# A change to a kernel

A Trainium2 kernel in raw Bass. Each change is traced through the code before it is run; then its result is given, and at the end why.

## The inputs

From the reference program:

~~~python
D_MODEL = 1024
BATCH = 1
SEQ = 256
DEPTH = 1
MEM_LEN = 256
EPS = 1e-6
MLA_HEADS = 8
Q_LORA = 384
KV_LORA = 256
D_NOPE = 64
D_ROPE = 32
D_QK = D_NOPE + D_ROPE
D_V = 64
MLA_WIDTH = MLA_HEADS * D_V
ROPE_THETA = 10000.0
Q_BLOCK = 128
SSM_GROUPS = 32
SSM_GROUP_CH = 16
SSM_WIDTH = SSM_GROUPS * SSM_GROUP_CH
SSM_STATE = 64
DT_MIN = 1e-3
DT_MAX = 1e-1
X_HEADS = 4
X_HEAD_DIM = 128
X_WIDTH = X_HEADS * X_HEAD_DIM
N_BRANCH = 3
D_FF = 2816
CONV_WIDTH = 3
IN_WIDTH = Q_LORA + KV_LORA + D_ROPE + SSM_WIDTH + X_WIDTH + N_BRANCH * D_MODEL
DEPTH_2 = 2
SB_HEADS = 4
SB_HEAD_DIM = 64
RET_HEADS = 4
RET_QK_DIM = 64
RET_V_DIM = 128
RET_CHUNK = 128
ROPE_BASE = 10000.0
POOL_GROUPS = 4
POOL_GROUP_DIM = 64
POOL_WINDOWS = (2, 4, 8, 16)
N_BRANCHES = 3
SB_W = SB_HEADS * SB_HEAD_DIM
RET_QK_W = RET_HEADS * RET_QK_DIM
RET_V_W = RET_HEADS * RET_V_DIM
POOL_W = POOL_GROUPS * POOL_GROUP_DIM
D_IN = SB_W * 3 + RET_QK_W * 2 + RET_V_W * 2 + POOL_W + N_BRANCHES * D_MODEL
def setup_inputs(seed=0):
    out = dict(first_inputs(seed))
    for name, value in second_inputs(seed + 1).items():
        if name != "x":
            out[name + "_2"] = value
    return out
def setup_inputs(seed=0):
    import zlib
    import numpy as np
    out = dict(_drawn_inputs(seed))
    spreads = {}
    factors = {'norm_mix_g': 6.448,
     'q_a_norm_g': 8.0,
     'kv_a_norm_g': 8.0,
     'q_norm_g': 8.0,
     'k_norm_g': 8.0,
     'ssm_lambda_re': 200.0,
     'ssm_b_re': 3.172,
     'ssm_b_im': 3.131,
     'ssm_c_re': 3.191,
     'ssm_c_im': 3.179,
     'b_glu': 49.483,
     'mem_norm_g': 8.0,
     'xq_norm_g': 8.0,
     'xk_norm_g': 8.0,
     'b_gate': 8.0,
     'norm_ffn_g': 2.826,
     'conv_b': 5.977,
     'g_ffn1_2': 5.147,
     'g_mix_2': 2.924,
     'pool_scale_2': 15.953,
     'g_ffn2_2': 19.612,
     'g_final_2': 23.158}
    for name, (base, spread) in spreads.items():
        noise = np.random.default_rng([zlib.crc32(name.encode()), seed]).standard_normal(out[name].shape)
        drawn = base * np.exp(spread * noise) if base else spread * noise
        out[name] = __import__('jax').numpy.asarray(drawn.astype(out[name].dtype))
    for name, factor in factors.items():
        out[name] = (out[name] * factor).astype(out[name].dtype)
    return out
~~~

## The kernel

This version passes the check below. Parts that the changes do not touch are left out, as marked.

~~~python
from contextlib import ExitStack
import numpy as np
import concourse.bass as bass
from concourse import mybir
F32 = mybir.dt.float32
FR = mybir.dt.float32r
I32 = mybir.dt.int32
ALU = mybir.AluOpType
ACT = mybir.ActivationFunctionType
AX = mybir.AxisListType
P = 128
TOK = 256
T = TOK // P
D = 1024
KD = D // P
EPS = 1e-6
H_MLA, DQK, DNOPE, DROPE, DV = 8, 96, 64, 32, 64
# ... lines 18 to 20 left out
GROUPS, GCH, NST = 32, 16, 64
ST = GROUPS * NST // P
DFF = 2816
NF = DFF // P
NI = NF // 2
LAYERS = 2
# ... lines 27 to 29 left out
UW = 2048
RING = 3
SPLIT = 4
# ... lines 33 to 39 left out
TWO_PI = 2.0 * np.pi
HALF_LOW = float(np.nextafter(np.float32(0.5), np.float32(0)))
PI_LOW = float(np.nextafter(np.float32(np.pi), np.float32(0)))
def _cody_waite():
# ... lines 44 to 47 left out
    b = cut(TWO_PI - a, 11)
    return a, b, float(np.float32(TWO_PI - a - b))
# ... lines 50 to 62 stand in the diff
               ("strict", 3 * P)):
    C2[_n] = (_at, _w)
# ... lines 65 to 68 left out
for _n, _w in (("g_ffn1", KD), ("g_mix", KD), ("g_ffn2", KD), ("pool_scale", 2), ("w_pool", 2 * P)):
# ... lines 70 to 90 left out
    def place(self, name, l=None):
# ... lines 92 to 101 left out
def make_plan():
# ... lines 103 to 107 left out
    def small(name, place, layer):
        plan.add(name, place, layer)
    def norm(tag, layer):
        for c in range(KD // 2):
            small(f"{tag}T{c}", None, layer)
# ... lines 113 to 123 left out
        for n, (name, place) in enumerate(names):
# ... lines 125 to 164 left out
    for u in range(U_MIX1):
        for j in UNITS1[u]:
            if mix_job(j, None, ("f0", None)):
                pass
            elif j in ("kv", "qa"):
# ... lines 170 to 182 stand in the diff
            small(j, place, None)
        if u == 6:
# ... lines 185 to 209 left out
        _, per, at = self.loops.pop()
        assert self.n - at == per, f"{self.eng}: {self.n - at} steps in a turn, not {per}"
        self.n = at + per * turns
def build_program(nc, ws, c1_d, c2_d, lc_d, bc_d, x_d, mem_d, pos_d, gfin_d, out_d):
    plan = make_plan()
    with ExitStack() as ctx:
# ... lines 216 to 218 left out
        def S(name):
            if name not in sems:
                sems[name] = ctx.enter_context(nc.semaphore(name))
            return sems[name]
        raw = sb("raw", [P, RING, UW])
        whi = sb("whi", [P, SPLIT, UW], FR)
        wlo = sb("wlo", [P, SPLIT, UW], FR)
        h_both = sb("h_both", [P, KD, 2, TOK], FR)
        h_hi, h_lo = h_both[:, :, 0, :], h_both[:, :, 1, :]
        b_hi = sb("b_hi", [P, KD, TOK], FR)
        b_lo = sb("b_lo", [P, KD, TOK], FR)
        x = sb("x_rows", [P, T, D])
        c1 = sb("c1", [P, NC1])
        lc = sb("lc", [P, NLC])
        sm = sb("sm", [P, 1008])
        pos = sb("pos", [P, T], I32)
# ... lines 235 to 239 left out
        big = ctx.enter_context(nc.psum_tensor("big", [P, 4, 512], F32))
        bigf = big[:, :, :].rearrange("p a b -> p (a b)")
        def norm_bank(first, c):
            return big[:, c, :] if first else pb[f"p{c}"][:, :]
        def area(at, n):
            return ar[:, at:at + n]
        XS, MG, GT, R, W = 0, 2048, 4096, 8192, 12288
        xs = area(XS, 2048).rearrange("p (t d) -> p t d", t=T)
        merged = area(MG, 2048).rearrange("p (m t) -> p m t", m=KD)
        junk_act, junk_act2, junk_dve = area(MG, 1024), area(MG + 1024, 512), area(MG + 1536, 512)
# ... lines 250 to 254 left out
        def col(name, k=0, n=1):
            a, _ = C1[name]
            return c1[:, a + k:a + k + n]
        ident, ones, causal = (c1[:, C1[n][0]:C1[n][0] + C1[n][1]] for n in ("ident", "ones", "causal"))
# ... lines 259 to 266 left out
        def small(n):
            a = smt[0]
            smt[0] += n
# ... lines 270 to 275 stand in the diff
        theta, rope_c, rope_s = ang[:, 0:ST], cos48[:, ST:], sin48[:, ST:]
        dt_, mag = small(ST), small(ST)
        tA, tB, tC, tD = small(ST), small(ST), small(ST), small(ST)
        f_re, f_im = small(ST), small(ST)
        turn_step, half_pi = small(ST), small(1)
# ... lines 281 to 283 left out
        gxx, gqk = small(1), small(1)
        hb = small(3 * KD + 4)
# ... lines 286 to 288 left out
        mq, mk, rq_, rk_, mkr, qsc = small(16), small(16), small(16), small(16), small(2), small(16)
# ... lines 290 to 292 left out
        E_c = area(W, ST * P).rearrange("p (j t) -> p j t", j=ST)
        E_s = area(W + ST * P, ST * P).rearrange("p (j t) -> p j t", j=ST)
# ... lines 295 to 302 left out
        e_turn, e_near = (area(GT + 2048 * i, 2048).rearrange("p (j t) -> p j t", j=ST) for i in range(2))
        kt_x = area(R, 1024).rearrange("p (h t) -> p h t", h=XH)
        v_x = area(R + 1024, 1024).rearrange("p (t n) -> p t n", t=T)
        q_x = area(R + 2048, 1024).rearrange("p (h t) -> p h t", h=XH)
        u_fm = area(R + 3072, 1024).rearrange("p (b t) -> p b t", b=4)
        k_x = area(MG, 1024).rearrange("p (t n) -> p t n", t=T)
# ... lines 309 to 338 left out
        def job_done(eng, name, l=None):
            eng.wait_ge(S("pe_done"), plan.done(name, l))
        def place_read(eng, name, l=None):
            wait(eng, plan.place(name, l) + "_read", plan.use(name, l) + 1)
        def place_free(eng, name, l=None):
            wait(eng, plan.place(name, l) + "_read", plan.use(name, l))
        def read_sem(name, l=None):
            return S(plan.place(name, l) + "_read")
        def bank(name, l=None):
            return pb[plan.place(name, l)]
# ... lines 349 to 352 left out
        def splits(n):
            return n * KD if n <= 2 else (2 * n - 2) * KD
# ... lines 355 to 366 stand in the diff
                for r in range(RING):
                    sp.wait_ge(S("split_done"), i * RING + (r + 1))
                    sp.dma_start(raw[:, r, :], ws[i * RING + (RING + r)]).then_inc(S(f"raw_in{r}"), 16)
            for u in range(RING + turns * RING, U_ALL):
                sp.wait_ge(S("split_done"), u - RING + 1)
                sp.dma_start(raw[:, u % RING, :], ws[u]).then_inc(S(f"raw_in{u % RING}"), 16)
            for n, t in enumerate((1, 0)):
                sp.wait_ge(S("out_ready"), n + 1)
                sp.dma_start(out_d[t], xs[:, t, :]).then_inc(S("out_sent"), 16)
            sp.wait_ge(S("out_sent"), 16 * T)
            for r in range(RING):
                sp.wait_ge(S(f"raw_in{r}"), 16 * len(range(r, U_ALL, RING)))
# ... lines 379 to 393 left out
        def split_dve(dve, s, l=None):
# ... lines 395 to 397 left out
            dve.wait_ge(S("hi_done"), u + 1)
            dve.tensor_tensor(wlo[:, slot(u), :], raw[:, u % RING, :], whi[:, slot(u), :].bitcast(F32), ALU.subtract)\
               .then_inc(S("split_done"), 1)
        @block.gpsimd
        def _(pool):
# ... lines 403 to 407 left out
            def rsqrt(dst, src, n, ready, v, done):
# ... lines 409 to 417 stand in the diff
                r = slot(u)
                pool.wait_ge(S("split_done"), u + 1)
                nc.gpsimd.dma_start(wlo[:, r, :], ws[u], accum_op=ALU.add).then_inc(S(f"lo_in{r}"), 16)
# ... lines 421 to 446 left out
        def _(pe):
            def mm3(out, s, m, start, stop):
                pe.matmul(out, s[0], m[0], start=start, stop=False)
                pe.matmul(out, s[0], m[1], start=False, stop=False)
                return pe.matmul(out, s[1], m[0], start=False, stop=stop)
            def w(k, l, a, n):
                r = slot(unit(k, l))
                return whi[:, r, a:a + n], wlo[:, r, a:a + n]
            def hk(k, lo=0, n=TOK):
                return h_hi[:, k, lo:lo + n], h_lo[:, k, lo:lo + n]
            def bk(k, lo=0, n=TOK):
                return b_hi[:, k, lo:lo + n], b_lo[:, k, lo:lo + n]
            def bk_from(k0):
                return lambda k, lo=0, n=TOK: bk(k0 + k, lo, n)
            def unit_in(k, l=None):
# ... lines 462 to 466 left out
                pe.wait_ge(S("split_done"), u + 1)
            def fin(ins):
                ins.then_inc(S("pe_done"), 1)
            def norm_T(n, first=False):
                def turn(t, ks):
                    for k in ks:
                        at = (k % 2) * TOK + t * P
# ... lines 474 to 486 stand in the diff
                    last = pe.transpose(bank_of(j), xs[:, t, j * P:(j + 1) * P], ident)
# ... lines 488 to 507 stand in the diff
                unit_in(k, l)
                place_free(pe, name, l)
                b = bank(name, l)
                fm(k, l, b[:, 0:TOK], hk, KD, 0, n)
                fin(fm(k, l, b[:, TOK:], hk, KD, 1))
# ... lines 513 to 570 left out
            def ffn(k0, l, tag, n, after):
# ... lines 572 to 578 left out
                def up(k, par, i):
                    unit_in(k, l)
# ... lines 581 to 595 stand in the diff
                        pe.wait_ge(S("h_lo"), splits(n) + ((1 - t) * KD + kk + 1))
                        for par in range(2):
                            for half in range(2):
                                out = pairs[:, 2 * par + half, :].rearrange("p (a t) -> p a t", a=2)
                                pe.matmul(out[:, :, t * P:(t + 1) * P], w(k0 + par, l, (half * KD + kk) * P, P)[0],
                                          h_both[:, kk, :, t * P:(t + 1) * P], start=t == 1 and kk == 0, stop=False)
                def first_low(k, par):
                    unit_in(k, l)
                    for half in range(2):
                        for kk in range(KD):
                            last = pe.matmul(pairs[:, 2 * par + half, 0:TOK], w(k, l, (half * KD + kk) * P, P)[1],
                                             h_hi[:, kk, :], start=False, stop=kk == KD - 1)
                    fin(last)
# ... lines 609 to 653 left out
                if after is not None:
# ... lines 655 to 661 stand in the diff
                for a in range(2):
# ... lines 663 to 676 left out
            def s5_out(j):
# ... lines 678 to 682 left out
                s = s5_p[j % 2]
# ... lines 684 to 690 stand in the diff
                        last = pe.transpose(big[:, h // 2, (h % 2) * TOK + t * P:(h % 2) * TOK + (t + 1) * P],
                                            k_x[:, t, h * XD:(h + 1) * XD], ident)
# ... lines 693 to 767 left out
            def m_out(g):
# ... lines 769 to 771 left out
                for h in range(4):
                    a = (4 * g + h) * DV
                    last = pv_product(pb["p3"][64 * (h % 2):64 * (h % 2) + 64, (h // 2) * TOK:(h // 2 + 1) * TOK],
                                      V_m[:, 0, a:a + DV], V_m[:, 1, a:a + DV], PT[:, h, :])
# ... lines 776 to 782 stand in the diff
                    place_free(pe, "c2")
                    fm(u, None, bank("c2")[:, 0:TOK], hk, KD, 0)
# ... lines 785 to 821 left out
                elif u == 26:
                    pe.wait_ge(S("y_lo"), 4)
                    branch(u, None, names, bk, 4)
# ... lines 825 to 839 stand in the diff
                if u == 10:
# ... lines 841 to 862 left out
            for l in range(LAYERS):
# ... lines 864 to 974 left out
                ffn(U_FFN + U_MIX2, l, "f2", l * 3 + 5, l * 3 + 6 if l + 1 < LAYERS else None)
# ... lines 976 to 998 stand in the diff
                copy(dst, bank(name, l)[:, :] if src is None else src, scale).then_inc(read_sem(name, l), 1)
            def gate(name, first, l=None, bias=None):
                job_done(act, name, l)
                b = bank(name, l)
                if bias is None:
                    act.activation(gates[:, first:first + 2, :], b[:, :].rearrange("p (a t) -> p a t", a=2), ACT.Tanh,
                                   scale=0.5).then_inc(read_sem(name, l), 1)
# ... lines 1006 to 1032 left out
            def ffn(k0, l, tag, conv=False, last=False):
# ... lines 1034 to 1055 left out
                if last:
                    return
# ... lines 1058 to 1079 stand in the diff
            for u in range(U_MIX1):
                name = UNITS1[u][0]
                if u < U_MIX1 - 1:
                    split_act(act, u)
                if u in (8, 9, 10):
                    job_done(act, name)
                    for c in range(2 if u < 10 else 1):
# ... lines 1087 to 1090 left out
                        copy(b_hi[:, kk, :], src, g).then_inc(S("c_hi"), 1)
# ... lines 1092 to 1108 left out
                if u == 26:
                    for j in range(2):
                        job_done(act, f"gl{j}")
                        for c in range(2):
                            m = 2 * j + c
                            ins = act.activation(sg_s[:, m, :], bank(f"gl{j}")[:, c * TOK:(c + 1) * TOK], ACT.Tanh,
                                                 scale=0.5, bias=hb[:, 3 * KD + m:3 * KD + m + 1])
                        ins.then_inc(read_sem(f"gl{j}"), 1)
# ... lines 1117 to 1139 stand in the diff
                    copy(kt2[:, 0, :], big[:, 0, :], gxx[:, 0:1])
                    copy(kt2[:, 1, :], big[:, 1, :], gxx[:, 0:1]).then_inc(read_sem("kT"), 1)
                if u in (4, 5):
                    h = 2 * (u - 4)
                    job_done(act, name)
# ... lines 1145 to 1150 stand in the diff
                    job_done(act, "xs")
                    act.wait_ge(S("x_neg"), 1)
                    act.wait_ge(S("E_ready"), 1)
                    for a in range(8):
                        ins = act.activation(p_x[:, a, :], bigf[:, a * TOK:(a + 1) * TOK], ACT.Exp,
                                             scale=xscl[:, a:a + 1], bias=xneg[:, a:a + 1],
                                             accum_out=xsum[:, a:a + 1])
                    ins.then_inc(read_sem("xs"), 1)
                if u == 10:
                    job_done(act, "xo")
                    copy(x_y, bigf[:, 0:1024]).then_inc(read_sem("xo"), 1)
                if u == 9:
                    job_done(act, "xp")
                    copy(pT_x, bigf).then_inc(read_sem("xp"), 1)
# ... lines 1165 to 1221 left out
            def squares(n, t, a, w, acc):
                return act.activation(junk_act[:, a:a + w], x[:, t, a:a + w], ACT.Square, scale=D ** -0.5,
                                      accum_out=ss[:, acc:acc + 1])
            def norm(n, tag, gain, last, last_l, split, l=None):
                act.wait_ge(S("x_t1a"), n - 1)
                squares(n, 1, 0, 512, 0)
                act.wait_ge(S("x_t1"), n - 1)
                squares(n, 1, 512, 512, 3).then_inc(S("sq_t1"), 1)
                def high(j, t, src):
                    copy(h_hi[:, j, t * P:(t + 1) * P], src, gain(j)).then_inc(S("h_hi"), 1)
                if tag is not None:
                    for j in range(KD):
                        if j % 4 == 0:
                            job_done(act, f"{tag}U{j // 4}", l)
                        high(j, 1, big[:, 2 + j // 4, (j % 4) * P:(j % 4 + 1) * P])
                act.wait_ge(S("x_t0"), n - 1)
                squares(n, 0, 0, 512, 1)
                place_read(act, last, last_l)
# ... lines 1240 to 1246 stand in the diff
                        job_done(act, f"{tag}T{j // 2}", l)
                    high(j, 0, big[:, j // 2, (j % 2) * P:(j % 2 + 1) * P])
                split_act(act, split, last_l)
            def layer_constants(l):
                act.wait_ge(S("h_lo"), splits(l * 3 + 3))
# ... lines 1252 to 1325 left out
        def _(dve):
            step = Steps(dve, S("dve_step"))
            f_c4 = area(GT + 1024, 1024).rearrange("p (a b t) -> p a b t", a=2, b=2)
            def tt(out, a, b, op):
                return dve.tensor_tensor(out, a, b, op)
            def ts(out, a, s1, op0, s2=None, op1=None):
                if op1 is None:
                    return dve.tensor_scalar(out, a, s1, None, op0)
                return dve.tensor_scalar(out, a, s1, s2, op0, op1)
            def stt(out, a, s, b, op0, op1):
# ... lines 1336 to 1359 stand in the diff
                    xx = x[:, t, nh * 512:(nh + 1) * 512]
                    return stt(xx, big[:, 2 * t + nh, :], scale, xx, ALU.mult, ALU.add)
                def lows(t, ks):
                    for j in ks:
# ... lines 1364 to 1367 left out
                        dve.wait_ge(S("h_hi"), splits(n) + ready)
                        stt(h_lo[:, j, t * P:(t + 1) * P], src, gain(j), h_hi[:, j, t * P:(t + 1) * P].bitcast(F32),
                            ALU.mult, ALU.subtract).then_inc(S("h_lo"), 1)
                job_done(dve, name + "t1a", l)
# ... lines 1372 to 1381 stand in the diff
                add(0, 0).then_inc(S("x_t0"), 1)
                if gain is not None:
                    lows(1, range(4))
                job_done(dve, name, l)
# ... lines 1386 to 1395 stand in the diff
                job_done(dve, name, l)
                g = gates[:, first + 2 * j:first + 2 * j + 2, :].rearrange("p a t -> p (a t)")
                acc = merged[:, 2 * j:2 * j + 2, :].rearrange("p a t -> p (a t)")
                dst = acc if start else tmp
                stt(dst, g, 1.0, bank(name, l)[:, :], ALU.add, ALU.mult).then_inc(read_sem(name, l), 1)
# ... lines 1401 to 1403 left out
                ins = tt(acc, acc, tmp, ALU.add)
                if last:
                    ins.then_inc(S("merged"), 1)
# ... lines 1407 to 1413 left out
            def ffn(k0, l, tag, scale, conv=False, last=False):
# ... lines 1415 to 1463 left out
                if last:
# ... lines 1465 to 1474 stand in the diff
            def s5_factors():
                dve.wait_ge(S("trig"), 2)
                dve.wait_ge(S("mag"), 1)
# ... lines 1478 to 1490 left out
            def s5_b_tiles():
# ... lines 1492 to 1495 left out
                for out, (a, b), op in ((0, (fr3, fi3), ALU.subtract), (1, (fi3, fr3), ALU.add)):
                    tt(btmp[:, 0], br, a, ALU.mult)
                    step(tt(btmp[:, 1], bi, b, ALU.mult))
                    for g in range(2):
                        s = slice(64 * g, 64 * g + 64)
                        ins = tt(bbd[s, out, :, GCH * g:GCH * (g + 1)], btmp[s, 0], btmp[s, 1], op)
# ... lines 1502 to 1511 left out
            def s5_b_in():
                job_done(dve, "bT")
                step(dve.tensor_copy(s5c[:, 0:512], big[:, 0, :]))
                dve.tensor_copy(s5c[:, 512:1024], big[:, 1, :]).then_inc(read_sem("bT"), 1)
                place_read(dve, "bT")
# ... lines 1517 to 1534 stand in the diff
                    col("inv_freq", 0, DROPE // 2).unsqueeze(1).to_broadcast([P, T, DROPE // 2]),
                    posf.unsqueeze(2).to_broadcast([P, T, DROPE // 2]), ALU.mult))
# ... lines 1537 to 1544 left out
            step(ts(tri_m, tri_w, float(np.float32(np.pi)), ALU.is_gt, -float(np.float32(TWO_PI)), ALU.mult))
# ... lines 1546 to 1561 stand in the diff
                    dve.wait_ge(S("E_ready"), 1)
# ... lines 1563 to 1571 left out
                for a in range(2):
                    ins = dve.tensor_tensor_scan(z[:, a * TOK:a * TOK + P], d, s5_m1[:, a * TOK:a * TOK + P], 0.0,
# ... lines 1574 to 1665 left out
            for u in range(U_MIX1):
# ... lines 1667 to 1671 left out
                        .then_inc(read_sem("cs"), 1)
# ... lines 1673 to 1688 left out
                if u in (8, 9, 10):
                    for c in range(2 if u < 10 else 1):
# ... lines 1691 to 1695 left out
                        ins = stt(b_lo[:, kk, :], bank(name)[:, c * TOK:(c + 1) * TOK], g, b_hi[:, kk, :].bitcast(F32),
                                  ALU.mult, ALU.subtract)
                    ins.then_inc(read_sem(name), 1)
                if u == 30:
                    mla_out_low(u - 29)
                if u < U_MIX1 - 1:
# ... lines 1702 to 1716 stand in the diff
                    ts(ssk, ssk, 1.0 / XD, ALU.mult, EPS, ALU.add).then_inc(S("kx_msq"), 1)
# ... lines 1718 to 1720 left out
                if u == 6:
                    job_done(dve, "ssq")
                    ts(msx, pb["p3"][:, 0:8], 1.0 / XD, ALU.mult, EPS, ALU.add).then_inc(read_sem("ssq"), 1)
# ... lines 1724 to 1776 left out
            for l in range(LAYERS):
# ... lines 1778 to 1847 left out
                add_norm(l * 3 + 6, f"f2D{NI - 1}", 1.0, l, None if last else lambda k: lcol("g_ffn1", k))
                if not last:
                    split_dve(dve, U_LAYER - 1, l)
            dve.wait_ge(S("gfin_in"), 16)
            for t in (1, 0):
                dve.wait_ge(S(f"rstd{t}"), 4 + 3 * LAYERS)
                stt(xs[:, t, :], x[:, t, :], rstd[:, t:t + 1], area(W, D), ALU.mult, ALU.mult).then_inc(S("out_ready"), 1)
def _units(v):
    def fm(wt, ks, ms):
        return [wt[k * P:(k + 1) * P, m * P:(m + 1) * P] for m in ms for k in ks]
# ... lines 1858 to 1864 left out
        out.append(np.concatenate(parts, axis=1))
# ... lines 1866 to 1871 left out
        for half in range(2):
# ... lines 1873 to 1969 left out
    for name, src in (("g_mem", "mem_norm_g"), ("g_mix", "norm_mix_g"), ("g_qa", "q_a_norm_g"),
                      ("g_kva", "kv_a_norm_g"), ("g_xq", "xq_norm_g"), ("g_xk", "xk_norm_g"), ("b_glu", "b_glu"),
                      ("g_ffn", "norm_ffn_g"), ("b_gate", "b_gate"), ("conv_b", "conv_b")):
        put(name, _cols(v[src][0]))
    put("ssm_d", _cols(v["ssm_d"][0].reshape(-1)))
    for name, src in (("gq_nope", "q_norm_g"), ("gk_nope", "k_norm_g")):
# ... lines 1976 to 2059 left out
~~~

## The check

Each version is built for the chip and then run in the instruction-level simulator with its race detector on. The run must end, and the outputs must be finite and agree with the reference within bounds. A version can fail by a data race, a semaphore race, a deadlock, NaN or inf, wrong values, a read of memory that it has not written, or a refusal by the build. The simulator fills memory that was never written with NaN and refuses most reads of bytes that still belong to an earlier tile.

## Change 1, to the kernel above

~~~diff
--- before.py
+++ after.py
@@ -50,13 +50,15 @@
 CW = _cody_waite()
 C1 = {}
 _at = 0
-for _n, _w in (("ident", P), ("ones", P), ("causal", 3 * P), ("g_mem", KD), ("g_mix", KD), ("g_qa", 3), ("g_kva", 2),
+for _n, _w in (("ident", P), ("g_mem", KD), ("g_mix", KD), ("inv_freq", DROPE // 2), ("lam_re", ST), ("lam_im", ST),
+               ("log_dt", ST), ("steps", P), ("ones", P), ("causal", 3 * P), ("g_qa", 3), ("g_kva", 2),
                ("g_xq", 1), ("g_xk", 1), ("b_glu", 4), ("ssm_d", 4), ("g_ffn", KD), ("b_gate", 3 * KD),
-               ("gq_nope", 1), ("gk_nope", 1), ("gq_rope", DROPE), ("gk_rope", DROPE), ("inv_freq", DROPE // 2),
-               ("lam_re", ST), ("lam_im", ST), ("log_dt", ST), ("steps", P), ("conv_b", 2 * NF), ("conv_w", 6 * NF)):
+               ("gq_nope", 1), ("gk_nope", 1), ("gq_rope", DROPE), ("gk_rope", DROPE),
+               ("conv_b", 2 * NF), ("conv_w", 6 * NF)):
     C1[_n] = (_at, _w)
     _at += _w
 NC1 = _at
+NC1_EARLY = C1["ones"][0]
 C2 = {}
 _at = 0
 for _n, _w in (("decay", RH * 3 * P), ("pool", 4 * 3 * P), ("cos", TOK), ("sin", TOK), ("rot", P), ("after", P),
@@ -170,13 +172,15 @@
                 small(j, "big", None)
             elif j[-2:] in ("u0", "u1", "u2"):
                 small(j, None, None)
+            elif j == "mv1":
+                small(j, "p3", None)
             elif u < 7:
                 part(j, None)
             else:
                 small(j, f"p{turn[0] % 2}", None)
                 turn[0] += 1
             plan.unit_end[(u, None)] = j
-        for j, place in {0: [(f"xT{c}", None) for c in range(KD // 2)], 3: [("kT", "big")], 5: [("bT", "big")], 6: [("ssq", "p3"), ("xs", "big")], 9: [("xp", "big")],
+        for j, place in {2: [(f"xT{c}", None) for c in range(KD // 2)], 4: [("kT", "big")], 5: [("bT", "big")], 6: [("ssq", "p3"), ("xs", "big")], 9: [("xp", "big")],
                          10: [("xo", "big")], 11: [("cs", "big")], 24: [("tq0", "big")], 25: [("sc0", "big")],
                          26: [("tq1", "big")], 27: [("sc1", "big")], 28: [("pt0", "big")],
                          29: [("pv0", "p3"), ("pt1", "big")], 30: [("pv1", "p3")]}.get(u, []):
@@ -270,6 +274,7 @@
             assert smt[0] <= 1008
             return sm[:, a:a + n]
         ss, msq, rstd = small(4), small(2), small(2)
+        ss_m, msq_m, rstd_m = small(2), small(2), small(2)
         neg_half = small(16)
         ang, tri_k, tri_r, tri_w, tri_m = small(48), small(48), small(48), small(48), small(48)
         cos48, sin48 = small(48), small(48)
@@ -355,12 +360,17 @@
         block = ctx.enter_context(nc.Block())
         @block.sync
         def _(sp):
-            sp.dma_start(c1[:, :], c1_d).then_inc(S("c1_in"), 16)
-            sp.dma_start(pos[:, :], pos_d).then_inc(S("pos_in"), 16)
-            for r in range(RING):
-                sp.dma_start(raw[:, r, :], ws[r]).then_inc(S(f"raw_in{r}"), 16)
-                if r == 0:
-                    sp.dma_start(x[:, :, :], x_d.rearrange("t p d -> p t d")).then_inc(S("x_in"), 16)
+            for half in range(2):
+                cs = slice(half * 512, half * 512 + 512)
+                sp.dma_start(xs[:, :, cs], mem_d.rearrange("t p d -> p t d")[:, :, cs])\
+                  .then_inc(S(("mem_a", "mem_b")[half]), 16)
+                for q in (2 * half, 2 * half + 1):
+                    cs = slice(q * 512, q * 512 + 512)
+                    sp.dma_start(raw[:, 0, cs], ws[0][:, cs]).then_inc(S(f"raw_q{q}" if q < 3 else "raw_in0"), 16)
+            sp.dma_start(raw[:, 1, :], ws[1]).then_inc(S("raw_in1"), 16)
+            sp.dma_start(x[:, :, :], x_d.rearrange("t p d -> p t d")).then_inc(S("x_in"), 16)
+            sp.dma_start(c1[:, NC1_EARLY:], c1_d[:, NC1_EARLY:]).then_inc(S("c1_rest"), 16)
+            sp.dma_start(raw[:, 2, :], ws[2]).then_inc(S("raw_in2"), 16)
             sp.dma_start(bcr, bc_d).then_inc(S("bc_in"), 16)
             turns = (U_ALL - RING) // RING
             with sp.Fori(0, turns) as i:
@@ -409,9 +419,9 @@
                 pool.wait_ge(S(ready), v)
                 nc.gpsimd.tensor_tensor(dst, src, neg_half[:, 0:n], ALU.pow).then_inc(S(done), 1)
             def norm(n):
-                rsqrt(rstd[:, 1:2], msq[:, 1:2], 1, "msq1", n + 1, "rstd1")
-                rsqrt(rstd[:, 0:1], msq[:, 0:1], 1, "msq0", n + 1, "rstd0")
-            norm(0)
+                rsqrt(rstd[:, 1:2], msq[:, 1:2], 1, "msq1", n, "rstd1")
+                rsqrt(rstd[:, 0:1], msq[:, 0:1], 1, "msq0", n, "rstd0")
+            rsqrt(rstd_m, msq_m, 2, "mem_msq", 1, "mem_rstd")
             norm(1)
             rsqrt(rsk, ssk, 8, "kx_msq", 1, "kx_rstd")
             def add_raw(u):
@@ -474,13 +484,13 @@
                         last = pe.transpose(norm_bank(first, k // 2)[:, at:at + P], xs[:, t, k * P:(k + 1) * P], ident)
                         if t == 0 and k % 2:
                             fin(last)
-                pe.wait_ge(S("xs_t1a"), n + 1)
+                pe.wait_ge(S("xs_t1a"), n)
                 turn(1, range(KD // 2))
-                pe.wait_ge(S("xs_t1b"), n + 1)
+                pe.wait_ge(S("xs_t1b"), n)
                 turn(1, range(KD // 2, KD))
-                pe.wait_ge(S("xs_t0a"), n + 1)
+                pe.wait_ge(S("xs_t0a"), n)
                 turn(0, range(KD // 2))
-                pe.wait_ge(S("xs_t0b"), n + 1)
+                pe.wait_ge(S("xs_t0b"), n)
                 turn(0, range(KD // 2, KD))
             def turn(t, ks, bank_of, per):
                 for j in ks:
@@ -488,20 +498,20 @@
                     if j % per == per - 1:
                         fin(last)
             def turn_1(half, n):
-                pe.wait_ge(S(f"xs_t1{'ab'[half]}"), n + 1)
+                pe.wait_ge(S(f"xs_t1{'ab'[half]}"), n)
                 turn(1, range(4 * half, 4 * half + 4), lambda j: big[:, 2 + half, (j % 4) * P:(j % 4 + 1) * P], 4)
             def turn_0(n):
                 def bank_of(j):
                     return big[:, j // 2, (j % 2) * P:(j % 2 + 1) * P]
-                pe.wait_ge(S("xs_t0a"), n + 1)
+                pe.wait_ge(S("xs_t0a"), n)
                 turn(0, range(KD // 2), bank_of, 2)
-                pe.wait_ge(S("xs_t0b"), n + 1)
+                pe.wait_ge(S("xs_t0b"), n)
                 pe.wait_ge(S("h_lo"), splits(n) + KD)
                 turn(0, range(KD // 2, KD), bank_of, 2)
             def fm(k, l, out, moving, K, m, n=None):
                 for kk in range(K):
                     if n is not None:
-                        pe.wait_ge(S("h_lo"), splits(n) + (KD + kk + 1))
+                        pe.wait_ge(S("h_lo"), splits(n) + ((KD if n > 1 else 0) + kk + 1))
                     last = mm3(out, w(k, l, (m * K + kk) * P, P), moving(kk), kk == 0, kk == K - 1)
                 return last
             def fm_unit(k, l, name, n=None):
@@ -581,15 +591,16 @@
                     up_bank_free(par, i)
                     for half in range(2):
                         out = pairs[:, 2 * par + half, :]
+                        def both(kk):
+                            return pe.matmul(out, w(k, l, (half * KD + kk) * P, P)[0],
+                                             h_both[:, kk, :, :].rearrange("p a t -> p (a t)"),
+                                             start=kk == 0, stop=kk == KD - 1)
+                        for kk in range(KD - 1):
+                            both(kk)
                         for kk in range(KD):
-                            hi, lo = w(k, l, (half * KD + kk) * P, P)
-                            both = h_both[:, kk, :, :].rearrange("p a t -> p (a t)")
-                            if kk < KD - 1:
-                                pe.matmul(out, hi, both, start=kk == 0, stop=False)
-                                pe.matmul(out[:, 0:TOK], lo, h_hi[:, kk, :], start=False, stop=False)
-                            else:
-                                pe.matmul(out[:, 0:TOK], lo, h_hi[:, kk, :], start=False, stop=False)
-                                last = pe.matmul(out, hi, both, start=False, stop=True)
+                            pe.matmul(out[:, 0:TOK], w(k, l, (half * KD + kk) * P, P)[1], h_hi[:, kk, :],
+                                      start=False, stop=False)
+                        last = both(KD - 1)
                     fin(last)
                 def first_high(t, n):
                     for kk in range(KD):
@@ -655,7 +666,14 @@
                     turn_1(1, after)
                 fin(down_part(k1 + 6, 0, 1, 2, stop=True))
             pe.wait_ge(S("c1_in"), 16)
-            norm_T(0, True)
+            for c in range(KD // 2):
+                if c % 2 == 0:
+                    pe.wait_ge(S(("mem_a", "mem_b")[c // 2]), 16)
+                for kk in (2 * c, 2 * c + 1):
+                    for t in range(T):
+                        at = (kk % 2) * TOK + t * P
+                        last = pe.transpose(norm_bank(True, c)[:, at:at + P], xs[:, t, kk * P:(kk + 1) * P], ident)
+                fin(last)
             def s5_b():
                 pe.wait_ge(S("bbd"), 1)
                 place_free(pe, "bT")
@@ -684,7 +702,6 @@
                 pe.matmul(out, Cl[0][:, j, :], s[:, 0:TOK], start=True, stop=False)
                 fin(pe.matmul(out, Cl[1][:, j, :], s[:, TOK:], start=False, stop=True))
             def x_kT():
-                pe.wait_ge(S("h_lo"), 2 * KD)
                 pe.wait_ge(S("kx_ready"), 1)
                 for h in range(XH):
                     for t in range(T):
@@ -776,7 +793,15 @@
                 fin(last)
             for u in range(U_MIX1):
                 names = UNITS1[u]
-                if u < 4:
+                if u == 0:
+                    for t in range(T):
+                        for q in range(4):
+                            if t == 0:
+                                pe.wait_ge(S("h_lo"), q + 1)
+                                pe.wait_ge(S("split_done" if q == 3 else f"lo_q{q}"), 1)
+                            last = mm3(bank(f"mk{t}")[:, :], bk(q, t * P, P), w(0, None, q * 512, 512), q == 0, False)
+                        fin(last)
+                elif u < 4:
                     tm_half(u, None, ("mk", "mv")[u // 2], u % 2, bk, 0 if u < 2 else None)
                 elif u == 10:
                     unit_in(u)
@@ -825,15 +850,15 @@
                 elif u == 33:
                     w_out(u, None, 2)
                 elif u < 33:
-                    fm_unit(u, None, names[0])
-                if u == 0:
-                    pe.wait_ge(S("h_lo"), KD)
+                    fm_unit(u, None, names[0], 1 if u == 4 else None)
+                if u == 2:
                     norm_T(1, True)
-                if u == 3:
+                if u == 4:
                     x_kT()
                 if u == 5:
                     s5_b()
                 if u == 6:
+                    pe.wait_ge(S("c1_rest"), 16)
                     x_scores()
                 if u == 9:
                     x_probs()
@@ -976,23 +1001,15 @@
         @block.scalar
         def _(act):
             step = Steps(act, S("act_step"))
-            act.dma_start(xs, mem_d.rearrange("t p d -> p t d")).then_inc(S("mem_in"), 16)
+            act.dma_start(c1[:, 0:NC1_EARLY], c1_d[:, 0:NC1_EARLY]).then_inc(S("c1_in"), 16)
+            act.dma_start(pos[:, :], pos_d).then_inc(S("pos_in"), 16)
             def copy(dst, src, scale=1.0):
                 return act.activation(dst, src, ACT.Copy, scale=scale)
-            def norm_rows(n, src, t1, t0):
-                act.wait_ge(S(t1[0]), t1[1])
-                act.activation(junk_act, src[:, 1, :], ACT.Square, scale=D ** -0.5, accum_out=ss[:, 0:1])\
-                   .then_inc(S("sq_t1"), 1)
-                act.wait_ge(S("rstd1"), n + 1)
-                copy(xs[:, 1, 0:512], src[:, 1, 0:512], rstd[:, 1:2]).then_inc(S("xs_t1a"), 1)
-                act.wait_ge(S(t0[0]), t0[1])
-                act.activation(junk_act2, src[:, 0, 0:512], ACT.Square, scale=D ** -0.5, accum_out=ss[:, 1:2])\
-                   .then_inc(S("sq_t0"), 1)
-            def norm_split(n, tag, dst, gain, l=None, first=False):
-                for k in range(KD):
+            def first_high(tag, dst, gain, ks):
+                for k in ks:
                     if k % 2 == 0:
-                        job_done(act, f"{tag}T{k // 2}", l)
-                    copy(dst[:, k, :], norm_bank(first, k // 2)[:, (k % 2) * TOK:(k % 2 + 1) * TOK], gain(k))\
+                        job_done(act, f"{tag}T{k // 2}")
+                    copy(dst[:, k, :], norm_bank(True, k // 2)[:, (k % 2) * TOK:(k % 2 + 1) * TOK], col(gain, k))\
                         .then_inc(S("h_hi"), 1)
             def evac(name, dst, l=None, scale=1.0, src=None):
                 job_done(act, name, l)
@@ -1058,22 +1075,34 @@
                 split_act(act, k0 + U_FFN - 2, l)
             act.wait_ge(S("c1_in"), 16)
             act.activation(dt_, col("log_dt", 0, ST), ACT.Exp).then_inc(S("dt"), 1)
-            act.wait_ge(S("s5_a"), 1)
-            act.activation(mag, tA, ACT.Exp).then_inc(S("mag"), 1)
+            def quarter(q):
+                act.wait_ge(S(f"raw_q{q}" if q < 3 else "raw_in0"), 16)
+                cs = slice(q * 512, q * 512 + 512)
+                copy(whi[:, 0, cs], raw[:, 0, cs]).then_inc(S("hi_done" if q == 3 else f"hi_q{q}"), 1)
             def first_split(r):
                 act.wait_ge(S(f"raw_in{r}"), 16)
                 copy(whi[:, r, :], raw[:, r, :]).then_inc(S("hi_done"), 1)
-            norm_rows(0, xs, ("mem_in", 16), ("mem_in", 16))
-            first_split(0)
-            norm_split(0, "mem", b_hi, lambda k: col("g_mem", k), first=True)
+            first_high("mem", b_hi, "g_mem", (0, 1))
+            quarter(0)
+            first_high("mem", b_hi, "g_mem", (2, 3))
+            for q in (1, 2, 3):
+                quarter(q)
+            first_high("mem", b_hi, "g_mem", range(4, KD))
+            act.wait_ge(S("s5_a"), 1)
+            act.activation(mag, tA, ACT.Exp).then_inc(S("mag"), 1)
             first_split(1)
-            job_done(act, "memT3")
-            norm_rows(1, x, ("x_in", 16), ("x_in", 16))
-            act.wait_ge(S("reduced"), 1)
-            act.activation(sin48, tri_r, ACT.Sin).then_inc(S("trig"), 1)
-            act.activation(cos48, tri_w, ACT.Sin).then_inc(S("trig"), 1)
+            for t in range(T):
+                ins = act.activation(area(GT + 1024 * t, 1024), xs[:, t, :], ACT.Square, scale=D ** -0.5,
+                                     accum_out=ss_m[:, t:t + 1])
+            ins.then_inc(S("mem_sq"), 1)
+            act.wait_ge(S("x_in"), 16)
+            act.activation(junk_act, x[:, 1, :], ACT.Square, scale=D ** -0.5, accum_out=ss[:, 0:1])\
+               .then_inc(S("sq_t1"), 1)
+            act.activation(junk_act2, x[:, 0, 0:512], ACT.Square, scale=D ** -0.5, accum_out=ss[:, 1:2])\
+               .then_inc(S("sq_t0"), 1)
             first_split(2)
-            norm_split(1, "x", h_hi, lambda k: col("g_mix", k), first=True)
+            act.wait_ge(S("rstd1"), 1)
+            copy(xs[:, 1, 0:512], x[:, 1, 0:512], rstd[:, 1:2]).then_inc(S("xs_t1a"), 1)
             def mla_out_high(g):
                 job_done(act, f"pv{g}")
                 copy(b_hi[:, 2 * g:2 * g + 2, :].rearrange("p a t -> p (a t)"), pb["p3"][:, :]).then_inc(S("pv_hi"), 1)
@@ -1117,23 +1146,24 @@
                 if u == 30:
                     mla_out_high(u - 29)
                 if u == 1:
+                    act.wait_ge(S("mem_rstd"), 1)
                     for t in range(T):
-                        evac(f"mk{t}", k_x[:, t, :])
+                        evac(f"mk{t}", k_x[:, t, :], scale=rstd_m[:, t:t + 1])
                     for t in range(T):
                         place_read(act, f"mk{t}")
                         ins = act.activation(sq_x[:, 2 * t:2 * t + 2, :].rearrange("p a t -> p (a t)"),
                                              k_x[:, t, :], ACT.Square)
                     ins.then_inc(S("kx_sq"), 1)
                 if u == 2:
-                    act.wait_ge(S("turns"), 1)
-                    act.activation(E_s, e_turn, ACT.Sin, scale=float(np.float32(TWO_PI)))
-                    step(act.activation(e_near, e_turn, ACT.Abs))
-                    act.activation(E_c, e_near, ACT.Sin, scale=-float(np.float32(TWO_PI)), bias=half_pi)\
-                       .then_inc(S("E_ready"), 1)
+                    first_high("x", h_hi, "g_mix", range(KD))
+                    act.wait_ge(S("reduced"), 1)
+                    act.activation(sin48, tri_r, ACT.Sin).then_inc(S("trig"), 1)
+                    act.activation(cos48, tri_w, ACT.Sin).then_inc(S("trig"), 1)
+                    act.wait_ge(S("c1_rest"), 16)
                 if u == 3:
-                    evac("mv0", v_x[:, 0, :])
-                    evac("mv1", v_x[:, 1, :])
-                if u == 4:
+                    evac("mv0", v_x[:, 0, :], scale=rstd_m[:, 0:1])
+                    evac("mv1", v_x[:, 1, :], scale=rstd_m[:, 1:2])
+                if u == 5:
                     job_done(act, "kT")
                     act.wait_ge(S("gxx"), 1)
                     kt2 = kt_x.rearrange("p (a h) t -> p a (h t)", a=2)
@@ -1145,6 +1175,12 @@
                     b2 = bank(name)[:, :].rearrange("p (a t) -> p a t", a=2)
                     copy(q_x[:, h:h + 2, :], b2)
                     act.activation(sq_x[:, h:h + 2, :], b2, ACT.Square).then_inc(read_sem(name), 1)
+                if u == 5:
+                    act.wait_ge(S("turns"), 1)
+                    act.activation(E_s, e_turn, ACT.Sin, scale=float(np.float32(TWO_PI)))
+                    step(act.activation(e_near, e_turn, ACT.Abs))
+                    act.activation(E_c, e_near, ACT.Sin, scale=-float(np.float32(TWO_PI)), bias=half_pi)\
+                       .then_inc(S("E_ready"), 1)
                 if u in (6, 7):
                     evac(name, u_fm[:, 2 * (u - 6):2 * (u - 6) + 2, :].rearrange("p a t -> p (a t)"))
                 if u == 7:
@@ -1240,7 +1276,7 @@
                 squares(n, 0, 512, 512, 2).then_inc(S("sq_t0"), 1)
                 if tag is None:
                     return
-                act.wait_ge(S("rstd0"), n + 1)
+                act.wait_ge(S("rstd0"), n)
                 copy(xs[:, 0, 512:], x[:, 0, 512:], rstd[:, 0:1]).then_inc(S("xs_t0b"), 1)
                 for j in range(KD):
                     if j % 2 == 0:
@@ -1336,24 +1372,10 @@
                 return dve.scalar_tensor_tensor(out=out, in0=a, scalar=s, in1=b, op0=op0, op1=op1)
             def low(dst, src, high):
                 return tt(dst, src, high.bitcast(F32), ALU.subtract)
-            def mean_t1(n):
-                dve.wait_ge(S("sq_t1"), n + 1)
-                ts(msq[:, 1:2], ss[:, 0:1], EPS, ALU.add).then_inc(S("msq1"), 1)
-            def mean_t0(n, src):
-                step(dve.tensor_tensor_reduce(out=junk_dve, in0=src[:, 0, 512:], in1=src[:, 0, 512:], scale=1.0 / D,
-                                              scalar=0.0, op0=ALU.mult, op1=ALU.add, accum_out=ss[:, 2:3]))
-                dve.wait_ge(S("sq_t0"), n + 1)
-                stt(msq[:, 0:1], ss[:, 1:2], EPS, ss[:, 2:3], ALU.add, ALU.add).then_inc(S("msq0"), 1)
-            def norm_scale(n, src):
-                dve.wait_ge(S("rstd1"), n + 1)
-                ts(xs[:, 1, 512:], src[:, 1, 512:], rstd[:, 1:2], ALU.mult).then_inc(S("xs_t1b"), 1)
-                dve.wait_ge(S("rstd0"), n + 1)
-                ts(xs[:, 0, 0:512], src[:, 0, 0:512], rstd[:, 0:1], ALU.mult).then_inc(S("xs_t0a"), 1)
-                ts(xs[:, 0, 512:], src[:, 0, 512:], rstd[:, 0:1], ALU.mult).then_inc(S("xs_t0b"), 1)
-            def norm_split(n, dst, high, gain, first=False):
-                for k in range(KD):
+            def first_low(n, dst, high, gain, ks):
+                for k in ks:
                     dve.wait_ge(S("h_hi"), n * KD + (k // 2 * 2 + 2))
-                    stt(dst[:, k, :], norm_bank(first, k // 2)[:, (k % 2) * TOK:(k % 2 + 1) * TOK], gain(k),
+                    stt(dst[:, k, :], norm_bank(True, k // 2)[:, (k % 2) * TOK:(k % 2 + 1) * TOK], col(gain, k),
                         high[:, k, :].bitcast(F32), ALU.mult, ALU.subtract).then_inc(S("h_lo"), 1)
             def add_norm(n, name, scale, l, gain):
                 def add(t, nh):
@@ -1372,10 +1394,10 @@
                 add(1, 0).then_inc(S("x_t1a"), 1)
                 job_done(dve, name + "t1", l)
                 add(1, 1).then_inc(S("x_t1"), 1)
-                dve.wait_ge(S("sq_t1"), n + 1)
+                dve.wait_ge(S("sq_t1"), n)
                 stt(msq[:, 1:2], ss[:, 0:1], EPS, ss[:, 3:4], ALU.add, ALU.add).then_inc(S("msq1"), 1)
                 if gain is not None:
-                    dve.wait_ge(S("rstd1"), n + 1)
+                    dve.wait_ge(S("rstd1"), n)
                     ts(xs[:, 1, 0:512], x[:, 1, 0:512], rstd[:, 1:2], ALU.mult).then_inc(S("xs_t1a"), 1)
                     ts(xs[:, 1, 512:], x[:, 1, 512:], rstd[:, 1:2], ALU.mult).then_inc(S("xs_t1b"), 1)
                 job_done(dve, "wou2" if name == "wo" else name + "t0a", l)
@@ -1386,10 +1408,10 @@
                 add(0, 1).then_inc(read_sem(name, l), 1)
                 if gain is not None:
                     lows(1, range(4, KD))
-                dve.wait_ge(S("sq_t0"), n + 1)
+                dve.wait_ge(S("sq_t0"), n)
                 stt(msq[:, 0:1], ss[:, 1:2], EPS, ss[:, 2:3], ALU.add, ALU.add).then_inc(S("msq0"), 1)
                 if gain is not None:
-                    dve.wait_ge(S("rstd0"), n + 1)
+                    dve.wait_ge(S("rstd0"), n)
                     ts(xs[:, 0, 0:512], x[:, 0, 0:512], rstd[:, 0:1], ALU.mult).then_inc(S("xs_t0a"), 1)
                     lows(0, range(KD))
             def gated(name, first, j, tmp, start, last, l=None):
@@ -1465,10 +1487,6 @@
                     return
                 split_dve(dve, k0 + U_FFN - 2, l)
             dve.wait_ge(S("c1_in"), 16)
-            step(ts(hb[:, 0:3 * KD], col("b_gate", 0, 3 * KD), 0.5, ALU.mult))
-            step(ts(hb[:, 3 * KD:], col("b_glu", 0, 4), 0.5, ALU.mult))
-            step(tt(gqk, col("gq_nope"), col("gk_nope"), ALU.mult))
-            tt(gxx, col("g_xq"), col("g_xk"), ALU.mult).then_inc(S("gxx"), 1)
             dve.wait_ge(S("dt"), 1)
             step(tt(theta, col("lam_im", 0, ST), dt_, ALU.mult))
             tt(tA, col("lam_re", 0, ST), dt_, ALU.mult).then_inc(S("s5_a"), 1)
@@ -1517,18 +1535,17 @@
             def first_split(r):
                 dve.wait_ge(S("hi_done"), r + 1)
                 low(wlo[:, r, :], raw[:, r, :], whi[:, r, :]).then_inc(S("split_done"), 1)
-            dve.wait_ge(S("mem_in"), 16)
-            mean_t1(0)
-            mean_t0(0, xs)
-            norm_scale(0, xs)
-            first_split(0)
-            norm_split(0, b_lo, b_hi, lambda k: col("g_mem", k), first=True)
+            def quarter(q):
+                dve.wait_ge(S("hi_done" if q == 3 else f"hi_q{q}"), 1)
+                cs = slice(q * 512, q * 512 + 512)
+                low(wlo[:, 0, cs], raw[:, 0, cs], whi[:, 0, cs]).then_inc(S("split_done" if q == 3 else f"lo_q{q}"), 1)
+            first_low(0, b_lo, b_hi, "g_mem", (0,))
+            quarter(0)
+            first_low(0, b_lo, b_hi, "g_mem", (1, 2, 3))
+            for q in (1, 2, 3):
+                quarter(q)
+            first_low(0, b_lo, b_hi, "g_mem", range(4, KD))
             first_split(1)
-            dve.wait_ge(S("x_in"), 16)
-            mean_t1(1)
-            mean_t0(1, x)
-            job_done(dve, "memT3")
-            norm_scale(1, x)
             dve.wait_ge(S("pos_in"), 16)
             step(dve.tensor_copy(posf, pos[:, :]))
             step(tt(ang[:, ST:].rearrange("p (t f) -> p t f", t=T),
@@ -1546,16 +1563,35 @@
             step(tt(tri_w, tri_w, tri_m, ALU.add))
             step(ts(tri_w, tri_w, PI_LOW, ALU.min, -PI_LOW, ALU.max))
             ts(tri_r, tri_r, PI_LOW, ALU.min, -PI_LOW, ALU.max).then_inc(S("reduced"), 1)
+            dve.wait_ge(S("mem_sq"), 1)
+            ts(msq_m, ss_m, EPS, ALU.add).then_inc(S("mem_msq"), 1)
+            dve.wait_ge(S("x_in"), 16)
+            step(dve.tensor_tensor_reduce(out=junk_dve, in0=x[:, 0, 512:], in1=x[:, 0, 512:], scale=1.0 / D,
+                                          scalar=0.0, op0=ALU.mult, op1=ALU.add, accum_out=ss[:, 2:3]))
+            dve.wait_ge(S("sq_t1"), 1)
+            ts(msq[:, 1:2], ss[:, 0:1], EPS, ALU.add).then_inc(S("msq1"), 1)
+            dve.wait_ge(S("sq_t0"), 1)
+            stt(msq[:, 0:1], ss[:, 1:2], EPS, ss[:, 2:3], ALU.add, ALU.add).then_inc(S("msq0"), 1)
             first_split(2)
-            norm_split(1, h_lo, h_hi, lambda k: col("g_mix", k), first=True)
+            job_done(dve, "memT3")
+            dve.wait_ge(S("rstd1"), 1)
+            ts(xs[:, 1, 512:], x[:, 1, 512:], rstd[:, 1:2], ALU.mult).then_inc(S("xs_t1b"), 1)
+            dve.wait_ge(S("rstd0"), 1)
+            ts(xs[:, 0, 0:512], x[:, 0, 0:512], rstd[:, 0:1], ALU.mult).then_inc(S("xs_t0a"), 1)
+            ts(xs[:, 0, 512:], x[:, 0, 512:], rstd[:, 0:1], ALU.mult).then_inc(S("xs_t0b"), 1)
+            dve.wait_ge(S("c1_rest"), 16)
+            step(ts(hb[:, 0:3 * KD], col("b_gate", 0, 3 * KD), 0.5, ALU.mult))
+            step(ts(hb[:, 3 * KD:], col("b_glu", 0, 4), 0.5, ALU.mult))
+            step(tt(gqk, col("gq_nope"), col("gk_nope"), ALU.mult))
+            tt(gxx, col("g_xq"), col("g_xk"), ALU.mult).then_inc(S("gxx"), 1)
             def s5_turns():
                 step(tt(e_turn, col("steps", 0, P).unsqueeze(1).to_broadcast([P, ST, P]),
                         turn_step.unsqueeze(2).to_broadcast([P, ST, P]), ALU.mult))
                 step(ts(e_near, e_turn, MAGIC, ALU.add))
                 step(ts(e_near, e_near, MAGIC, ALU.subtract))
+            def s5_parts():
                 step(tt(e_turn, e_turn, e_near, ALU.subtract))
                 ts(e_turn, e_turn, HALF_LOW, ALU.min, -HALF_LOW, ALU.max).then_inc(S("turns"), 1)
-            s5_turns()
             def s5_scan(j):
                 job_done(dve, f"bu{j}")
                 if j == 0:
@@ -1702,15 +1738,18 @@
                     split_dve(dve, u)
                 if u == 7:
                     s5_scan(u - 7)
-                if u == 0:
+                if u == 2:
                     s5_factors()
-                if u == 2:
                     s5_b_tiles()
                 if u == 3:
+                    s5_turns()
+                if u == 4:
+                    s5_parts()
                     s5_c_tiles()
                 if u == 5:
                     s5_b_in()
                 if u == 1:
+                    first_low(1, h_lo, h_hi, "g_mix", range(KD))
                     dve.wait_ge(S("kx_sq"), 1)
                     step(dve.tensor_reduce(ssk, sq_x.rearrange("p a t -> p (a t)").rearrange("p (a d) -> p a d", a=8),
                                            AX.X, ALU.add))
~~~

### Trace

1. The hunks in order.
- C1 is reordered, giving `NC1_EARLY`.
- The plan puts `mv1` in `p3`, xT0..3 after unit 2 and kT after unit 4.
- Six `sm` columns are added (`ss_m`, `msq_m`, `rstd_m`).
- SP loads mem in halves and unit 0 in quarters. c1 splits into `c1_in` and `c1_rest`.
- Pool: `norm(0)` goes, waits on msq become `n`, and `mem_rstd` is new.
- PE: xs_* waits drop by one, `up` is reordered, the mem transposes run on raw rows, unit 0 runs by quarters, and norm_T moves to u == 2.
- ACT: new start, `mem_sq` squares into GT, and k_x/v_x scaled by `rstd_m`.
- DVE: waits on sq/rstd drop by one, with `quarter`, `first_low`, and s5 work moved to later units.

2. New constants. The early part of c1 ends at `ones`, so it holds ident, g_mem, g_mix, inv_freq, lam_re, lam_im, log_dt and steps. Reads before `c1_rest` are exactly these: ident on PE, log_dt on ACT, lam_* and inv_freq on DVE. b_gate, b_glu, gq_nope and g_xq are read after `dve.wait_ge(S("c1_rest"), 16)`. `x_scores` has its own wait. The two DMAs write disjoint columns. Nothing is left open among the printed reads.

3. Unit 0 by quarters. ACT waits for raw_q0, raw_q1, raw_q2 and raw_in0 at 16 and increments hi_q0..2, then hi_done to 1. DVE follows with lo_q0..2 and split_done to 1. PE for q = 0 waits for h_lo 1 and lo_q0; for q = 3, for h_lo 4 and split_done 1. For t = 1 the same data is already waited for. SP reloads raw[:, 0] only after split_done 1, which DVE reaches last of its four quarters. DVE does (0,), quarter 0, (1,2,3), quarters 1..3; ACT does (0,1), quarter 0, (2,3), quarters 1..3. DVE k = 3 needs h_hi 4, which ACT provides before quarter 1. No cycle arises here.

4. Does removing `pe.wait_ge(S("h_lo"), KD)` before norm_T expose the `big` banks? norm_T now comes after unit 2. Unit 1 calls `tm_half` with n = 0 and takes b rows 4..7; its body is left out. If it waits per row as `fm` does, h_lo 8 is passed there, after both readers of all four banks. The printed lines give no evidence against this, so it stays as an unseen dependence.

5. xs reuse. ACT squares the mem rows, then waits for rstd1 1 before writing xs[:, 1, 0:512]; it has passed memT3 in `first_high(..., range(4, KD))`. DVE writes xs only after mem_sq 1 and memT3. The squares go into GT..GT+2047, which is e_turn; DVE writes e_turn at u == 3, after its mem_sq wait. junk_act at MG is written by ACT, as is k_x at u == 1. These orders hold.

6. The cross-engine cycle near u = 1..5. DVE at u = 1 splits, then `first_low(1, ...)` waits for h_hi 10, from ACT at u == 2. ACT at u = 1 needs mk (PE unit 1) and mem_rstd; mem_rstd needs mem_msq, which DVE wrote before the loop. ACT at u = 2 needs xT, which PE makes after unit 2, whose split_done 3 comes from DVE `first_split(2)`. PE needs xs_t0b 1, also before the loop. At u = 2 DVE waits for trig 2, which ACT sends after the x highs. kT is evacuated at ACT u == 5, before PE's bT needs `big`; turns comes from DVE u == 4. No cycle in the printed lines.

7. h_lo counts. `fm` for n = 1 now waits for 8 + 0 + kk + 1 = 9..16, matching x lows after eight mem lows. For n = 2 the added term is still KD. splits() is unchanged, and h_lo/h_hi still count both first norms.

8. `up`: the first `both(0)` has start, the low products accumulate, and `both(KD-1)` stops. The start clears the bank once and no second start follows, so the sum is whole.

9. The semaphores whose base moved. sq_t1, sq_t0, msq1, msq0, xs_* and rstd* used to be incremented for n = 0 and n = 1, and now only from n = 1. Their waits became `n`. First trip: n = 1 waits for 1. Middle: in n = 5, five increments and a wait of 5. Last: the printed `add_norm(l * 3 + 6, ...)` with l = 1 is n = 9, so msq1 reaches 9 and `rsqrt(rstd[:, 1:2], msq[:, 1:2], 1, "msq1", n, "rstd1")` brings rstd1 to 9.

10. Is every reader of these adjusted? The end of the DVE block reads, outside every hunk: `dve.wait_ge(S(f"rstd{t}"), 4 + 3 * LAYERS)`. With LAYERS = 2 that is 10. Before the change norms 0..9 made ten increments of each, exactly 10. Now norms 1..9 make nine. The memory norm signals `mem_rstd`, and kx signals `kx_rstd`, so neither adds to rstd1 or rstd0. The Pool calls for later norms are left out, but each waits for msq at n, and DVE supplies nine msq increments; a tenth call would itself stall for msq at 10. So rstd1 stays at 9 and DVE waits at t = 1 for ever.

11. Consequence: `out_ready` is never incremented, SP stays at `sp.wait_ge(S("out_ready"), n + 1)` with n = 0, and the output is never sent. This holds on every schedule.

12. Weighing: steps 2 to 8 found no printed race or bad operand, with unseen parts of `tm_half` and of the sm total remaining. The count of 9 against 10 is certain. The forecast is a hang at the final scaling, after all the layers.

Verdict before the run: it deadlocks (chance of passing: 3 in 100).

### Result

The version deadlocked.

~~~text
DeadlockException: Deadlock detected!
simulate(): machine quiescent with 7 timeline(s) still parked — deadlock:
  The program has branches, so an instruction said to be still to come may never run.
  Core 0: DVE is stuck at I-15558 (TensorScalarPtr, kernel.py:1372): rstd1 (Sem119) is 9 and must be >= 10. Everything found on this core that adds to it has run; PL I-236 (TensorTensor, kernel.py:420) is the last in program order.
  Core 0: SP is stuck at I-105 (DMACopy, kernel.py:385): out_ready (Sem112) is 0 and must be >= 1. DVE I-15558 (TensorScalarPtr, kernel.py:1372) would add 1, but DVE is stuck at it; 1 more instruction would add to it.
  Core 0: PL is stuck at I-15575 (EventSemaphore, just after kernel.py:420): barrier_Pool_Activation_PE_DVE_SP_gather (Sem96) is 2 and must be >= 4. SP I-15572 (Drain) would add 1, but comes 5 instructions after I-105, where SP is stuck; 1 more instruction would add to it.
  Core 0: PE is stuck at I-15569 (EventSemaphore, just after kernel.py:461): barrier_Pool_Activation_PE_DVE_SP_release (Sem97) is 0 and must be >= 1. PL I-15576 (EventSemaphore) would add 4, but comes 1 instruction after I-15575, where PL is stuck.
  Core 0: ACT is stuck at I-15567 (EventSemaphore, just after kernel.py:1259): barrier_Pool_Activation_PE_DVE_SP_release (Sem97) is 0 and must be >= 1. PL I-15576 (EventSemaphore) would add 4, but comes 1 instruction after I-15575, where PL is stuck.
~~~

## Trying a fix

Step 10 found it: DVE is stuck at I-15558 because rstd1 is 9 and must be >= 10; SP's out_ready wait only follows. The final wait must count norms 1..9, thus 3 + 3 * LAYERS. The same line also serves rstd0; no other printed wait keeps the old base.

~~~diff
--- before.py
+++ after.py
@@ -1890,5 +1890,5 @@
             dve.wait_ge(S("gfin_in"), 16)
             for t in (1, 0):
-                dve.wait_ge(S(f"rstd{t}"), 4 + 3 * LAYERS)
+                dve.wait_ge(S(f"rstd{t}"), 3 + 3 * LAYERS)
                 stt(xs[:, t, :], x[:, t, :], rstd[:, t:t + 1], area(W, D), ALU.mult, ALU.mult).then_inc(S("out_ready"), 1)
 def _units(v):
~~~

With LAYERS = 2 the wait becomes 9, which the ninth norm's Pool write reaches for both rstd1 and rstd0, so the final scaling still follows the last reciprocal root and both out_ready increments come. No space or order changes. The run had already passed every layer without a reported race; what remains open includes the final scaling and the output stores, which that run did not reach, and the output values, never compared before, notably the rescaled memory path. Chance of passing: 90 in 100.

The patched version passed the check.

The pass confirms the count: a wait for 9 is met, and the outputs, compared for the first time, agree within the bounds. It does not show the patched version on a chip, where it was not run. The patch cures the fault, since the wait still follows the final norm's write of `rstd`. It adds no order, and the memory norm stays off these semaphores, so nothing of the change is given up.

## Why change 1 failed

A wait for more than the sum of all the increments that can reach its semaphore never passes. The rule comes from the code and the message. The earlier kernel kept the closing total right because `norm(0)` on Pool also incremented both semaphores, so ten norms met the ten that was asked for.

A chip would hang too (not run), since the Trainium skill's page "Debugging Trainium Hangs" names unsatisfiable semaphore waits as a cause.

The trace in hindsight. The forecast was right. Step 10 decided it, and step 11 followed it to SP with the right engine and row.

Step 2 is false in "Reads before `c1_rest` are exactly these": the list omits g_mem, read by ACT and DVE in the first `first_high` and `first_low`, and g_mix, read by ACT in `first_high("x", h_hi, "g_mix", range(KD))` before its `c1_rest` wait. Both lie in the early part, so no fault follows.

Step 4 rested on the left-out body of `tm_half`, and step 12 on the unseen sm total. The build and the pass of the patched version settle both for the check.

To carry over. When a stage stops incrementing a counting semaphore, search for every wait on it, outside the diff too, especially a closing total such as `4 + 3 * LAYERS`, and recount the increments against it.
